# A change to a kernel

A Trainium2 kernel in Tile. Each change is traced through the code before it is run; then its result is given, and at the end why.

## The inputs

From the reference program:

~~~python
D_MODEL = 1024
BATCH = 1
SEQ = 1024
DEPTH = 2
DEC_BATCH = 1
DEC_SEQ = 32
PAST_LEN = 256
CHUNK = 64
N_MIXERS = 2
N_RET_LAYERS = (DEPTH + 1) // 2
N_GLA_LAYERS = DEPTH // 2
RET_HEADS = 4
RET_DK = D_MODEL // RET_HEADS
RET_DV = 2 * D_MODEL // RET_HEADS
RET_QK = RET_HEADS * RET_DK
RET_V = RET_HEADS * RET_DV
ROPE_BASE = 10000.0
GLA_HEADS = 4
GLA_DK = D_MODEL // 2 // GLA_HEADS
GLA_DV = D_MODEL // GLA_HEADS
GLA_QK = GLA_HEADS * GLA_DK
GLA_V = GLA_HEADS * GLA_DV
GLA_GATE_RANK = 16
GLA_TAU = 16.0
D_FF = 2816
CONV_W = 3
EPS = 1e-6
kernel_name = "hybrid_retention_gla_convffn_step"
_drawn_inputs = setup_inputs
def setup_inputs(seed: int = 0) -> dict:
    key = jax.random.key(seed)
    ks = jax.random.split(key, 24)
    nrm = lambda k, shape, s: jax.random.normal(k, shape, dtype=jnp.float32) * s
    D = D_MODEL
    return {
        "x_prompt": nrm(ks[0], (BATCH, SEQ, D), 1.0),
        "x_sample": nrm(ks[1], (DEC_BATCH, DEC_SEQ, D), 1.0),
        "state_ret": nrm(ks[2], (N_RET_LAYERS, DEC_BATCH, RET_HEADS, RET_DK, RET_DV), 0.5),
        "state_gla": nrm(ks[3], (N_GLA_LAYERS, DEC_BATCH, GLA_HEADS, GLA_DK, GLA_DV), 0.5),
        "cache_conv": nrm(ks[4], (DEPTH, DEC_BATCH, CONV_W - 1, 2 * D_FF), 1.0),
        "norm_mix": 1.0 + nrm(ks[5], (DEPTH, D), 0.02),
        "norm_ffn": 1.0 + nrm(ks[6], (DEPTH, D), 0.02),
        "norm_final": 1.0 + nrm(ks[7], (D,), 0.02),
        "ret_w_in": nrm(ks[8], (N_RET_LAYERS, D, 2 * RET_QK + 2 * RET_V), D ** -0.5),
        "ret_gn_g": 1.0 + nrm(ks[9], (N_RET_LAYERS, RET_HEADS, RET_DV), 0.02),
        "ret_w_out": nrm(ks[10], (N_RET_LAYERS, RET_V, D), RET_V ** -0.5),
        "gla_w_in": nrm(ks[11], (N_GLA_LAYERS, D, 2 * GLA_QK + 2 * GLA_V + GLA_GATE_RANK), D ** -0.5),
        "gla_w_a2": nrm(ks[12], (N_GLA_LAYERS, GLA_GATE_RANK, GLA_QK), GLA_GATE_RANK ** -0.5),
        "gla_b_a": nrm(ks[13], (N_GLA_LAYERS, GLA_QK), 0.01),
        "gla_norm_g": 1.0 + nrm(ks[14], (N_GLA_LAYERS, GLA_HEADS, GLA_DV), 0.02),
        "gla_w_out": nrm(ks[15], (N_GLA_LAYERS, GLA_V, D), GLA_V ** -0.5),
        "ffn_w_up": nrm(ks[16], (DEPTH, D, 2 * D_FF), D ** -0.5),
        "ffn_conv_w": nrm(ks[17], (DEPTH, CONV_W, 2 * D_FF), CONV_W ** -0.5),
        "ffn_conv_b": nrm(ks[18], (DEPTH, 2 * D_FF), 0.01),
        "ffn_w_down": nrm(ks[19], (DEPTH, D_FF, D), D_FF ** -0.5),
    }
def setup_inputs(seed=0):
    import zlib
    import numpy as np
    out = dict(_drawn_inputs(seed))
    spreads = {}
    factors = {'norm_final': 2.859,
     'ret_gn_g': 3.52,
     'gla_b_a': 8.0,
     'gla_norm_g': 6.459,
     'ffn_conv_b': 5.482}
    for name, (base, spread) in spreads.items():
        noise = np.random.default_rng([zlib.crc32(name.encode()), seed]).standard_normal(out[name].shape)
        drawn = base * np.exp(spread * noise) if base else spread * noise
        out[name] = __import__('jax').numpy.asarray(drawn.astype(out[name].dtype))
    for name, factor in factors.items():
        out[name] = (out[name] * factor).astype(out[name].dtype)
    return out
~~~

## The kernel

This version passes the check below. Parts that the changes do not touch are left out, as marked.

~~~python
from contextlib import ExitStack
import numpy as np
import concourse.bass as bass
import concourse.tile as tile
from concourse import mybir
from concourse._compat import with_exitstack
F32 = mybir.dt.float32
F32R = mybir.dt.float32r
U32 = mybir.dt.uint32
AF = mybir.ActivationFunctionType
ALU = mybir.AluOpType
PSUM = bass.MemoryType.PSUM
P = 128
D = 1024
KT = 8
TP = 1024
TS = 32
T = TP + TS
PAST = 256
CH = [(0, 352), (352, 352), (704, 352)]
TH = 264
CQ = [(c * TH, TH) for c in range(4)]
CM = [(0, 384), (384, 384), (768, 288)]
RH, RDK, RDV = 4, 256, 512
GH, GDK, GDV = 4, 128, 256
NF = 22
NUP = 44
NS = 16
NPAIR = 4
# ... lines 30 to 35 left out
    c0, n = CM[c]
# ... lines 37 to 44 left out
def trunk_kernel(ctx: ExitStack, tc: tile.TileContext, io):
    nc = tc.nc
    V, S, G, PE = nc.vector, nc.scalar, nc.gpsimd, nc.tensor
    def pool(name, bufs=1, **kw):
        return tc.tile_pool(name=name, bufs=bufs, reuse_waits="tile", **kw)
# ... lines 50 to 53 left out
    def const(name, shape, dt=F32, pl=None):
        t = (pl or cp).tile(shape, dt, tag=name, name=name)
        nc.sync.dma_start(t, io[name])
        return t
    def order(ins, after):
        tc.add_manual_dep(ins.ins, after.ins.name,
                          mybir.DependencyInfo(mybir.DependencyClass.NoSync,
                                               mybir.DependencyReason.DATA),
                          reason="activation tables")
    XA = bp.tile([P, 2 * KT * T], F32R, tag="XA", name="XA")
    xh, xl = [XA[:, j * KT * T:(j + 1) * KT * T].rearrange("p (k t) -> p k t", k=KT) for j in range(2)]
    R = bp.tile([P, T], F32, tag="R", name="R")
    rc = bp.tile([P, 12], F32, tag="rc", name="rc")
    gcol = const("gcol", [P, 5, KT])
# ... lines 68 to 70 left out
    def uid():
        cnt[0] += 1
        return cnt[0]
    def raw_tile(name):
        return wp.tile([P, D], F32, tag="raw", name=name, bufs=3)
    def w_tile(name):
        return wp.tile([P, D], F32R, tag="w", name=name, bufs=10)
    def load_w(src, dst=None, after=None):
        i = uid()
        raw = raw_tile(f"raw{i}")
        nc.sync.dma_start(raw, src)
        hi, lo = dst or (w_tile(f"whi{i}"), w_tile(f"wlo{i}"))
        ins = S.copy(hi, raw), V.tensor_tensor(lo, raw, hi.bitcast(F32), op=ALU.subtract)
        if after is not None:
            for a, b in zip(ins, after):
                order(a, b)
        return hi, lo
    ahead = {}
    def preload(*keys):
        for k in keys:
            ahead[k] = load_w(io[k[0]][k[1:]])
    def weights(*key):
        return ahead.pop(key) if key in ahead else load_w(io[key[0]][key[1:]])
    def proj(ps, w, c0, n):
        hi, lo = w
        for kt in range(KT):
            k = slice(kt * P, kt * P + P)
            rh = xh[:, kt, c0:c0 + n]
            PE.matmul(ps, hi[:, k], rh, start=kt == 0, stop=False)
            PE.matmul(ps, hi[:, k], xl[:, kt, c0:c0 + n], start=False, stop=False)
            mm = PE.matmul(ps, lo[:, k], rh, start=False, stop=kt == KT - 1)
        return mm
    sqb = [2]
    def sumsq(ss, kt, src, n, on_dve=False):
# ... lines 105 to 109 left out
        s_ = ss[kt % len(ss)]
# ... lines 111 to 119 left out
    def split_x(idx, src, kt, c0, n):
        g = gcol[:, idx, kt:kt + 1]
        ins = S.activation(xh[:, kt, c0:c0 + n], src, AF.Copy, scale=g)
        V.scalar_tensor_tensor(xl[:, kt, c0:c0 + n], src, g, xh[:, kt, c0:c0 + n].bitcast(F32),
                               op0=ALU.mult, op1=ALU.subtract)
        return ins
    last_r = [None]
    def rms_a(ss, c, ps, again=False, after=None):
# ... lines 128 to 132 left out
        for m in range(3):
            for s_ in ss:
                mm = PE.matmul(ps[:, m:m + 1], s_[:, m * P:m * P + P], ones[:, 0:1],
# ... lines 136 to 144 left out
        V.tensor_tensor(t_, r_, r_, op=ALU.mult)
        V.scalar_tensor_tensor(t_, t_, -0.5, m_, op0=ALU.mult, op1=ALU.mult)
        V.scalar_tensor_tensor(r_, t_, 1.5, r_, op0=ALU.add, op1=ALU.mult)
# ... lines 148 to 151 left out
    def rms_b(dg, c, ps, copy=True):
        c0, n = CM[c]
        mm = PE.matmul(ps[:, :n], ones, dg.rearrange("p m t -> p (m t)")[:, :n], start=True, stop=True)
# ... lines 155 to 157 left out
    def rms_row(ss, c0, n, ps, after=None, join=False):
# ... lines 159 to 162 left out
        ps = ps[:, :n]
        for j, s_ in enumerate(ss):
            mm = PE.matmul(ps, ones, s_[:, :n], start=j == 0, stop=j == len(ss) - 1)
# ... lines 166 to 173 left out
        V.tensor_tensor(t_, r_, r_, op=ALU.mult)
        V.scalar_tensor_tensor(t_, t_, -0.5, m_, op0=ALU.mult, op1=ALU.mult)
        V.scalar_tensor_tensor(r_, t_, 1.5, r_, op0=ALU.add, op1=ALU.mult)
# ... lines 177 to 183 left out
    def value_rows(ps, w, t0, xs):
        for kt in range(KT):
            hi, lo = w(kt)
            if t0 < TP:
# ... lines 188 to 190 left out
                PE.matmul(ps, xl[:, kt, t0:t0 + P], hi, start=False, stop=kt == KT - 1)
                continue
            if kt:
                PE.matmul(ps[:3 * TS], xs[:, kt, 0:3 * TS], lo, start=False, stop=False)
            PE.matmul(ps, xs[:, kt], hi, start=kt == 0, stop=kt == KT - 1)
            if kt == 0:
                PE.matmul(ps[:3 * TS], xs[:, kt, 0:3 * TS], lo, start=False, stop=False)
    def stack_left(dst, src, scale):
        a, b, c, d = [dst[j:j + TS] for j in range(0, P, TS)]
        S.activation(a, src, AF.Copy, scale=scale)
        V.scalar_tensor_tensor(b, src, scale, a.bitcast(F32), op0=ALU.mult, op1=ALU.subtract)
        S.activation(c, src, AF.Copy, scale=scale)
        S.activation(d, src, AF.Copy, scale=scale)
    def stack_v(dst, ps):
        l = slice(2 * TS, 3 * TS)
        return (S.activation(dst, ps, AF.Copy, scale=rc[:, 8:9]),
                V.scalar_tensor_tensor(dst[l], ps[l], rc[l, 8:9], dst[l].bitcast(F32),
# ... lines 208 to 214 stand in the diff
    gk = []
    def gla_constants(gp):
        ba = gp.tile([P, GH], F32, tag="ba", name="ba")
        smask = gp.tile([P, 384], F32, tag="smask", name="smask")
        dmask = gp.tile([P, P], F32, tag="dmask", name="dmask")
        lmask = gp.tile([P, 4, P // 2], U32, tag="lmask", name="lmask")
        wa = gp.tile([P, KT, 32], F32R, tag="wa", name="wa")
        w2s = gp.tile([96, GH * GDK], F32R, tag="w2s", name="w2s")
        gk.extend([ba, smask, dmask, lmask, wa, w2s])
# ... lines 224 to 227 left out
        war = raw_tile("war")[:, :P].rearrange("p (k a) -> p k a", k=KT)
        nc.sync.dma_start(war, io["w_ga"])
        S.copy(wa[:, :, 0:16], war)
        V.tensor_tensor(wa[:, :, 16:32], war, wa[:, :, 0:16].bitcast(F32), op=ALU.subtract)
        w2r = raw_tile("w2r")[:32, :GH * GDK]
        nc.sync.dma_start(w2r, io["w2s"])
# ... lines 234 to 239 stand in the diff
        nc.sync.dma_start(rg, io["w_dn"][l, p, q])
        nc.sync.dma_start(rv, io["w_dn"][l, p, q + NPAIR])
        a, b = slice(0, 512), slice(512, 1024)
        V.tensor_tensor(rv[:, a], rv[:, a], rv[:, b], op=ALU.add)
        V.tensor_tensor(rg[:, a], rv[:, a], rg[:, a], op=ALU.subtract)
        V.tensor_tensor(rg[:, b], rg[:, b], rg[:, a], op=ALU.subtract)
# ... lines 246 to 266 stand in the diff
            tcs = rk.tile([P, 2, 384], F32, tag="tcs", name=f"tc{i}")
            tsn = rk.tile([P, 2, 384], F32, tag="tsn", name=f"ts{i}")
            cb = cos[:, c0:c0 + n].unsqueeze(1).to_broadcast([P, 2, n])
# ... lines 270 to 280 stand in the diff
            for c, (c0, n) in enumerate(CM):
                xc = xp.tile([P, KT, 384], F32, tag="xc", name=f"xc{c0}")
                step = 2 if c == 0 else 8
                for kt in range(0, KT, step):
                    nc.sync.dma_start(xc[:, kt:kt + step, :n], io["xT"][:, kt:kt + step, c0:c0 + n])
                    if c == 0 and kt in (0, 6):
# ... lines 287 to 296 stand in the diff
                c0, n = CM[c]
                for kt in range(KT):
                    ins = split_x(0, xs[c][:, kt, :n], kt, c0, n)
                while copies:
                    order(copies.pop(), ins)
            def squares(c):
                stage[c] = new_ss(2)
                for kt in range(KT):
                    sumsq(stage[c], kt, xs[c][:, kt, :CM[c][1]], CM[c][1])
            def norm_first(c, after):
                stage[c] = rms_a(stage[c], c, rsm(f"pn{uid()}"), True, after)
            def norm_last(c, after):
                c0, n = CM[c]
# ... lines 310 to 316 stand in the diff
                mm = proj(ps[:, 0, :n], w01[0], c0, n)
# ... lines 318 to 324 stand in the diff
                    splits(c + 1)
                if c:
# ... lines 327 to 342 stand in the diff
            sl = rp.tile([P, 2, RDV], F32R, tag="Sl", name=f"Sl{i}", bufs=2)
# ... lines 344 to 359 stand in the diff
                i = uid()
                t0 = m * P
                L = P if m < 8 else TS
                c, off = m // 3, (m % 3) * P
                qv, kv = qs[c], ks[c]
                samp = m == 8
                li = 1 if samp else 0
                if m == 6:
                    s_in = raw_tile(f"S{i}").rearrange(
                        "p (d e) -> p d e", d=2)
                    nc.sync.dma_start(s_in, io["state_ret"][h].rearrange("(d p) e -> p d e", p=P))
                pss = pp.tile([P, 512], F32, tag="sm", name=f"pss{i}", bufs=2)
# ... lines 372 to 374 left out
                pm = rp.tile([P, P], F32, tag="pm", name=f"pm{i}", bufs=2)
                V.tensor_tensor(pm[:L, :L], pss[:L, :L], rmask[:L, h, :L], op=ALU.mult)
# ... lines 377 to 379 left out
                else:
                    pl = rp.tile([P, P], F32R, tag="pl", name=f"pl{i}", bufs=2)
                    S.copy(ph, pm)
                    V.tensor_tensor(pl, pm, ph.bitcast(F32), op=ALU.subtract)
                pk = pp.tile([P, 2, P], F32, tag="sm", name=f"pk{i}", bufs=2)
# ... lines 385 to 394 left out
                if m == 8:
                    st = s_in
# ... lines 397 to 425 left out
                pu = pp.tile([P, 2, RDV], F32, tag="pj", name=f"pu{i}", bufs=2)
# ... lines 427 to 438 left out
                sn = rp.tile([P, 2, RDV], F32, tag="S", name=f"Sn{i}", bufs=2)
                if cross:
                    V.scalar_tensor_tensor(sn, st, float(GAMMA[h] ** L), pu, op0=ALU.mult, op1=ALU.add)
                else:
                    S.copy(sn, pu)
                st = sn
                if m >= 7:
                    dst = io["o_ret_p"] if m == 7 else io["o_ret_s"]
                    nc.sync.dma_start(dst[h].rearrange("(d p) e -> p d e", p=P), sn)
                bs = rp.tile([P, 6], F32, tag="bs", name=f"bs{i}", bufs=2)
                mv = rp.tile([P, 2], F32, tag="mv", name=f"mv{i}", bufs=2)
                ab = rp.tile([P, 4], F32, tag="ab", name=f"ab{i}", bufs=2)
                V.bn_stats(bs[:L], po[:L])
                V.bn_aggr(mv[:L], bs[:L])
                V.tensor_scalar(ab[:L, 0:1], mv[:L, 1:2], rcol[:L, h, 3:4], EPS,
                                op0=ALU.mult, op1=ALU.add)
                S.activation(ab[:L, 1:2], ab[:L, 0:1], AF.Sqrt)
                V.reciprocal(ab[:L, 1:2], ab[:L, 1:2])
                V.tensor_tensor(ab[:L, 2:3], ab[:L, 1:2], rcol[:L, h, 2:3], op=ALU.mult)
                V.scalar_tensor_tensor(ab[:L, 3:4], mv[:L, 0:1], -1.0, ab[:L, 2:3],
                                       op0=ALU.mult, op1=ALU.mult)
# ... lines 460 to 469 stand in the diff
                    if end:
# ... lines 471 to 477 stand in the diff
                norm(rsm)
        tails.append(norm)
        es.close()
    def gla(closers):
        ba, smask, dmask, lmask, wa, w2s = gk
        es = ExitStack()
        g1 = es.enter_context(pool("g1"))
        pp = es.enter_context(pool("gps", space=PSUM))
        def t384(pl, tag, dt=F32, bufs=2, w=384):
            return pl.tile([P, w], dt, tag=tag, name=f"{tag}_{uid()}", bufs=bufs)
        wq, wk = {}, {}
        def groups_of(c):
            return [(0, 3, P)] if c < 2 else [(0, 2, P), (2, 3, TS)]
        def qk_products(h, c):
            c0, n = CM[c]
# ... lines 493 to 525 left out
        def weigh(h, c, bqk):
            b, q, k = bqk
            c0, n = CM[c]
            X = {}
# ... lines 530 to 561 left out
        def scores(h, c, w):
            q, k, X, qh, ql, kd, eL = w
# ... lines 564 to 609 left out
        wv = {}
# ... lines 611 to 698 left out
            def finish():
                attend(2)
                for m0, m1, L in groups:
                    m_ = ss[:L, m0:m1, 1]
                    r_ = ss[:L, m0:m1, 2]
                    t_ = ss[:L, m0:m1, 3]
                    V.tensor_scalar(m_, ss[:L, m0:m1, 0], 1.0 / GDV, EPS, op0=ALU.mult, op1=ALU.add)
                    expln(t_, m_, AF.Ln)
                    expln(r_, t_, AF.Exp, scale=-0.5)
                    V.tensor_tensor(t_, r_, r_, op=ALU.mult)
                    V.scalar_tensor_tensor(t_, t_, -0.5, m_, op0=ALU.mult, op1=ALU.mult)
                    V.scalar_tensor_tensor(r_, t_, 1.5, r_, op0=ALU.add, op1=ALU.mult)
                    for mi in range(m0, m1):
                        V.tensor_scalar(oraw[:L, mi], oraw[:L, mi], ss[:L, mi, 2:3], None, op0=ALU.mult)
# ... lines 713 to 736 left out
            ps = pp.tile([P, 512], F32, tag="pj", name=f"pa{c0}", bufs=2)
# ... lines 738 to 771 left out
    def run_tails(sm):
        while tails:
            tails.pop()(sm)
    def later(todo, k):
        for _ in range(min(k, len(todo))):
            todo.pop(0)()
    class Down:
# ... lines 779 to 793 left out
        def load(self, c, kt):
            if (c, kt) in self.ops:
                return
            c0, n = self.chunks[c]
            if kt not in self.keep:
                w = load_w(self.wsrc(kt))
            else:
                if kt not in self.kept:
                    self.kept[kt] = load_w(self.wsrc(kt), self.room("kw"))
                w = self.kept[kt]
            hr = self.room("hr")[:, :n]
            nc.sync.dma_start(hr, self.hsrc(kt)[:, c0:c0 + n])
            hh, hl = self.room("hh"), self.room("hl")
            S.copy(hh[:, :n], hr)
            V.tensor_tensor(hl[:, :n], hr, hh[:, :n].bitcast(F32), op=ALU.subtract)
            self.ops[c, kt] = w, (hh, hl)
        def run(self, room, evict, norm_a, norm_b, done, nxt=()):
            self.room = room
            nk, sm, keep = self.nk, self.sm, self.keep
            todo, ss, last = [], None, None
            for c, (c0, n) in enumerate(self.chunks):
# ... lines 815 to 822 left out
                def mm(i, nt):
                    if nt not in ps:
                        ps[nt] = sm("pd")
                    k = slice(nt * P, nt * P + P)
                    w, h = self.ops[c, kts[i]]
# ... lines 828 to 831 left out
                for i, kt in enumerate(kts):
                    self.load(c, kt)
                    if c == len(self.chunks) - 1 and i == nk - 3:
                        preload(*nxt)
                    if prev is None or i > J:
                        for nt in range(KT):
# ... lines 838 to 843 stand in the diff
                        for nt in range(KT - 1):
                            mm(i, nt)
                        if i == J - 1:
                            dg[0] = norm_a(c - 1, prev)
                    else:
                        first = 5 if norm_b else 3
                        for nt in range(first):
                            mm(i, nt)
                        if norm_b:
                            norm_b(c - 1, dg[0])
                        for k in range(J):
                            mm(k, KT - 1)
                        for nt in range(first, KT):
                            mm(i, nt)
# ... lines 858 to 864 stand in the diff
        rooms = [XA[:, o * sz:(o + 1) * sz] for o in range(8)] + [XB[:, o * sz:(o + 1) * sz] for o in range(6)]
        rooms = [r.rearrange("p (j k t) -> p j k t", j=2, k=4) for r in rooms]
        return [dict(zip(ORD, rooms[7 * s:7 * s + 7])) for s in range(2)]
    def x_sums(X, x1, x2):
        lo, hi = slice(0, 4), slice(4, 8)
        b11, b21, b12, b22 = x1[:, lo], x1[:, hi], x2 and x2[:, lo], x2 and x2[:, hi]
        def split(o, v):
            def run():
                S.copy(X[o][:, 0], v)
                V.tensor_tensor(X[o][:, 1], v, X[o][:, 0].bitcast(F32), op=ALU.subtract)
            return run
        def minus(d, a, b):
            return lambda: V.tensor_tensor(d, a, b, op=ALU.subtract)
        if x2 is None:
            return [split(1, b11), split(2, b21)]
# ... lines 880 to 918 stand in the diff
            self.l, self.X, self.sm, self.room, self.early = l, X, sm, room, early
            self.stg = [AR[:, o:o + KT * TH].rearrange("p (k t) -> p k t", k=KT) for o in SX]
            self.out = [AR[:, o:o + 4 * TH] for o in (0, 4 * TH)]
            self.res = [AR[:, o:o + 4 * TH] for o in (8288, 8288 + 4 * TH)]
            self.W, self.todo = {}, []
        def staged(self, p, s, j):
            c0 = CQ[2 * s + j][0]
            nc.sync.dma_start(self.stg[j], scr_h[KT * p:KT * p + KT, :, c0:c0 + TH].rearrange("k p t -> p k t"))
        def operands(self, s):
            X = self.X[s]
            lo, hi = slice(0, 4), slice(4, 8)
            b11, b21, b12, b22 = [x[:, k] for x in self.stg for k in (lo, hi)]
            def split(o, v):
                def run():
                    S.copy(X[o][:, 0], v)
                    V.tensor_tensor(X[o][:, 1], v, X[o][:, 0].bitcast(F32), op=ALU.subtract)
                return run
            def minus(d, a, b):
                return lambda: V.tensor_tensor(d, a, b, op=ALU.subtract)
            self.todo += [split(1, b11), minus(b12, b12, b11), split(2, b21), split(5, b12), minus(b12, b22, b12),
                          split(6, b12), minus(b11, b12, b11), split(7, b11), minus(b21, b12, b21), split(4, b21),
                          split(3, b22)]
        def weights(self, p, q):
# ... lines 942 to 945 left out
            v, rv = w_tile(f"wv{uid()}"), raw_tile(f"rv{uid()}")
# ... lines 947 to 958 left out
        def run(self):
# ... lines 960 to 968 left out
            def snap(b):
                t = self.room("sn")
                S.copy(t, b)
                return t
            def one(u, m):
# ... lines 974 to 980 left out
                def put(j, half, op, t, b):
                    V.tensor_tensor(c[:, j, half * TH:half * TH + TH], t, b, op=op)
# ... lines 983 to 994 left out
            for n, u in enumerate(units):
                p, q, s = u
                order_ = (1, 2, 5, 6, 7, 4) if q == 0 else (1, 2, 6, 5, 7, 4)
                for i, m in enumerate(order_):
# ... lines 999 to 1002 left out
                    if u == (0, 1, 1) and i == 0:
                        while self.todo:
# ... lines 1005 to 1008 left out
                        self.early(i // 2)
                    one(u, m)
                    self.step()
                last = u
            one(last, 3)
    def ffn_up(l, X, todo, fc, sm, nxt, after):
# ... lines 1015 to 1043 stand in the diff
            parts = [(2 + t0, 0, TH)] if t0 + TH <= TP else [(2 + t0, 0, TP - t0), (TP + 4, TP - t0, TS)]
            for d, o, n in parts:
                V.tensor_tensor(u[:, d:d + n], t[:, o:o + n], b[:, o:o + n], op=op)
        def snap(b):
            t = room("sn")
            S.copy(t, b)
            return t
        def product(f, s, i, after):
            m = FIRST.get((f, s), ORD)[i]
            if i == 0:
                unit[f, s] = {}
                if s == 0:
                    u = U[f] = room("u").rearrange("p (j t) -> p j t", j=2)
                    G.memset(u[:, :, 0:2], 0.0)
                    for j in range(2):
                        G.tensor_copy(u[:, j, TP + 2:TP + 4], cc[:, j * NF + f])
# ... lines 1060 to 1075 left out
        seq = [(k, 0, k) for k in range(7 * NF)]
# ... lines 1077 to 1079 left out
        for n, (_, s, k) in enumerate(sorted(seq)):
# ... lines 1081 to 1090 left out
            mm = product(f, s, i, after)
            nxt.step()
            after = None
# ... lines 1094 to 1099 left out
    def second(l, scr, wg, wo, gncol, ntile, nxt):
        last = l == 1
        idx = 2 * l + 1
        es, en = ExitStack(), ExitStack()
        nps[0] = en.enter_context(pool(f"n{l}", side="right"))
        fp = es.enter_context(pool(f"f{l}", side="right"))
        pp = es.enter_context(pool(f"pps{l}", space=PSUM))
        def sm(name):
            return pp.tile([P, 512], F32, tag="ps", name=f"{name}{uid()}", bufs=8)
        gn = fp.tile([P, ntile], F32, tag="gn", name=f"gn{l}")
        nc.sync.dma_start(gn, gncol)
# ... lines 1111 to 1115 left out
        ear = ExitStack()
        AR = ear.enter_context(pool(f"ar{l}", side="right")).tile([P, 10408], F32, tag="AR", name=f"AR{l}")
        def rooms(**rings):
            at = dict.fromkeys(rings, 0)
            def room(name):
                home, offs, size = rings[name]
                o = offs[at[name] % len(offs)]
                at[name] += 1
                return home[:, o:o + size]
            return room
# ... lines 1126 to 1132 stand in the diff
            for c, (c0, n) in enumerate(CH):
                ps = sm("pg")
                proj(ps[:, :n], w, c0, n)
                V.tensor_tensor(sg[:, c0:c0 + n], ps[:, :n], R[:, c0:c0 + n], op=ALU.mult)
            run_tails(sm)
            S.activation(sg, sg, AF.Silu)
            V.scalar_tensor_tensor(sg, o, gn[:, f:f + 1], sg, op0=ALU.mult, op1=ALU.mult)
            nc.sync.dma_start(scr[f], sg)
        down = Down(NF - NS, lambda k: io["w_down"][l, k], lambda k: scr_h[NS + k], CM, scr_x, sm,
                    range(NF - NS), 3)
        with pool(f"xb{l}") as xbp:
            XB = xbp.tile([P, 48 * TH], F32R, tag="XB", name=f"XB{l}")
            X = x_room(XB)
            o = 8 * TH + 6 * D
            rest = rooms(xr=(AR, [0, 16 * TH, 8 * TH], 8 * TH), hr=ring(24 * TH, TH, 4),
                         kw=ring(8 * TH, 2 * D, 3, XB), hh=ring(o, TH, 8, XB), hl=ring(o + 8 * TH, TH, 8, XB))
# ... lines 1149 to 1156 left out
            def norm(c, ss, after=None):
                rms_row(ss, *CQ[c], sm("pn"), after, c < 3)
            first = []
            def done(c, xr):
                c0, n = CQ[c]
                out = []
                for kt in range(KT):
                    def run(kt=kt):
                        a = xr[:, kt]
                        V.scalar_tensor_tensor(a, a, gcol[:, idx, kt:kt + 1], R[:, c0:c0 + n],
                                               op0=ALU.mult, op1=ALU.mult)
# ... lines 1168 to 1173 left out
            d1 = Down(ntile, lambda k: io[wo][k], lambda k: scr[k], CQ, scr_x if l else io["xT"], sm,
                      range(2, 5), 4)
            ss, todo, xr = d1.run(droom, evict, norm, None, done)
            later(todo, len(todo))
            todo = [lambda after: norm(3, ss, after)] + done(3, xr)
# ... lines 1179 to 1182 left out
        def second_room(dp):
            kw = []
            rest = rooms(xr=ring(0, KT * 384, 2), hr=ring(6344, 384, 3), sq=ring(7496, 384, 6))
# ... lines 1186 to 1205 left out
        with pool("db") as dp:
# ... lines 1207 to 1212 left out
            ss, todo, xr = down.run(second_room(dp), evict,
# ... lines 1214 to 1222 left out
    def final_phase(down, room, sm):
# ... lines 1224 to 1239 left out
        def norm(c, ss):
            rms_row(ss, *CM[c], sm("pn"), None, c < 2)
        def scale(c, xr, kt):
            c0, n = CM[c]
            a = xr[:, kt:kt + 2]
            eng = G if c == 2 and kt == 6 else V
            eng.tensor_tensor(a, a, R[:, c0:c0 + n].unsqueeze(1).to_broadcast([P, 2, n]), op=ALU.mult)
            (S if c == 2 and kt % 4 else nc.sync).dma_start(io["o_y"][:, kt:kt + 2, c0:c0 + n], a)
        def done(c, xr):
            return [lambda kt=kt: scale(c, xr, kt) for kt in range(0, KT, 2)]
        ss, todo, xr = down.run(room, evict, norm, None, done)
# ... lines 1251 to 1253 left out
        for kt in (6, 0, 2, 4):
# ... lines 1255 to 1258 left out
def _constants():
# ... lines 1260 to 1266 left out
    rmask = np.zeros((P, RH, P), np.float64)
    rcol = np.zeros((P, RH, 4), np.float64)
# ... lines 1269 to 1283 left out
    sm = np.ones((P, 384), f)
# ... lines 1285 to 1287 left out
def _layout(inp):
# ... lines 1289 to 1302 left out
    qk = ktiles(w[:, :2048])
# ... lines 1304 to 1306 left out
    d["w_rg"] = ktiles(w[:, 4096:])
# ... lines 1308 to 1312 left out
    qk = ktiles(w[:, :1024])
# ... lines 1314 to 1320 left out
    d["w_go"] = asc(a["gla_w_out"][0].reshape(8, P, D))
    d["w_up"] = np.stack([ktiles(a["ffn_w_up"][l]) for l in range(2)])
    wd = a["ffn_w_down"]
    d["w_dn"] = np.stack([np.stack([ktiles(wd[l, D * p:D * p + D]) for p in range(2)]) for l in range(2)])
    d["w_down"] = asc(wd[:, NS * P:].reshape(2, NF - NS, P, D))
# ... lines 1326 to 1330 left out
_OUTS = {
    "o_y": (P, KT, T),
    "o_ret_p": (RH, RDK, RDV),
    "o_ret_s": (RH, RDK, RDV),
    "o_gla_p": (GH, GDK, GDV),
    "o_gla_s": (GH, GDK, GDV),
# ... lines 1337 to 1343 stand in the diff
    nc = _bacc.Bacc("TRN2", target_bir_lowering=False, num_devices=1, dynamic_dma_scratch_size=1024)
    arrays = _layout(inputs)
    io = {}
    for name, a in arrays.items():
        io[name] = nc.dram_tensor(name, a.shape, mybir.dt.from_np(a.dtype), kind="ExternalInput").ap()
    for name, shape in _OUTS.items():
        io[name] = nc.dram_tensor(name, shape, F32, kind="ExternalOutput").ap()
    for name, shape in _SCRATCH.items():
        io[name] = nc.dram_tensor(name, shape, F32, kind="Internal").ap()
# ... lines 1353 to 1355 left out
    y = r["o_y"].transpose(2, 1, 0).reshape(T, D)
# ... lines 1357 to 1367 left out
~~~

## The check

Each version is built for the chip and then run in the instruction-level simulator with its race detector on. The run must end, and the outputs must be finite and agree with the reference within bounds. A version can fail by a data race, a semaphore race, a deadlock, NaN or inf, wrong values, a read of memory that it has not written, or a refusal by the build. The simulator fills memory that was never written with NaN and refuses most reads of bytes that still belong to an earlier tile. Tile gives a tile its slot at its first write; tiles of one tag take their slots in the order in which the code first writes them, while other ready work may be reordered; a deadlock over slots is found when the kernel is built.

## Change 1, to the kernel above

~~~diff
--- before.py
+++ after.py
@@ -208,7 +208,7 @@
                                        op0=ALU.mult, op1=ALU.subtract))
     scr_o = [io["scr_or"], io["scr_og"]]
     scr_x = io["scr_x"]
-    scr_w = io["scr_w"]
+    scr_w, scr_g, scr_qk = io["scr_w"], io["scr_g"], io["scr_qk"]
     ident = cp.tile([P, P], F32, tag="ident", name="ident")
     def ones_ident():
         nc.sync.dma_start(ident, io["ident"])
@@ -234,6 +234,64 @@
         S.copy(w2s[0:32], w2r)
         S.copy(w2s[32:64], w2r)
         V.tensor_tensor(w2s[64:96], w2r, w2s[0:32].bitcast(F32), op=ALU.subtract)
+    ORD = (1, 2, 6, 5, 7, 4, 3)
+    def pair_weights(sa, sb):
+        rg, rv = raw_tile(f"rg{uid()}"), raw_tile(f"rv{uid()}")
+        nc.sync.dma_start(rg, sa)
+        nc.sync.dma_start(rv, sb)
+        a, b = slice(0, 512), slice(512, 1024)
+        def split(src, name):
+            h, l_ = w_tile(f"{name}h{uid()}"), w_tile(f"{name}l{uid()}")
+            S.copy(h, src)
+            V.tensor_tensor(l_, src, h.bitcast(F32), op=ALU.subtract)
+            return h, l_
+        g = split(rg, "wg")
+        V.tensor_tensor(rv[:, a], rv[:, a], rv[:, b], op=ALU.add)
+        V.tensor_tensor(rg[:, a], rv[:, a], rg[:, a], op=ALU.subtract)
+        V.tensor_tensor(rg[:, b], rg[:, b], rg[:, a], op=ALU.subtract)
+        v = w_tile(f"wv{uid()}")
+        S.copy(v[:, a], rv[:, b])
+        V.tensor_tensor(v[:, b], rv[:, b], v[:, a].bitcast(F32), op=ALU.subtract)
+        V.tensor_tensor(rv[:, b], rv[:, b], rg[:, a], op=ALU.subtract)
+        s2 = split(rg, "ws")
+        s1 = split(rv, "wt")
+        return {1: (g[0][:, a], g[1][:, a]), 2: (g[0][:, b], g[1][:, b]),
+                6: (s2[0][:, a], s2[1][:, a]), 3: (s2[0][:, b], s2[1][:, b]),
+                5: (s1[0][:, a], s1[1][:, a]), 7: (s1[0][:, b], s1[1][:, b]),
+                4: (v[:, a], v[:, b])}
+    def seven(m, d, w, x, sm, snap, put, after=None):
+        bank = {1: "a", 6: "a", 7: "a", 2: "b", 4: "b", 5: "c", 3: "c"}[m]
+        if bank not in d:
+            d[bank] = sm("pu")
+        ps = d[bank][:, :TH]
+        wh, wl = w[m]
+        x = x[m]
+        for kt in range(4):
+            k = slice(kt * P, kt * P + P)
+            mm = PE.matmul(ps, wh[:, k], x[:, 0, kt], start=m in (1, 2, 4, 5) and kt == 0, stop=False,
+                           skip_group_check=True)
+            if after is not None and kt == 0:
+                order(mm, after)
+            PE.matmul(ps, wh[:, k], x[:, 1, kt], start=False, stop=False, skip_group_check=True)
+            mm = PE.matmul(ps, wl[:, k], x[:, 0, kt], start=False, stop=kt == 3, skip_group_check=True)
+        if m == 1:
+            d[1] = snap(ps)
+        elif m == 2:
+            put(0, 0, ALU.add, d[1], ps)
+        elif m == 6:
+            d[2] = snap(ps)
+        elif m == 7:
+            d[3] = snap(ps)
+            put(1, 1, ALU.add, d[3], d["c"][:, :TH])
+            if 4 in d:
+                put(1, 0, ALU.subtract, d[3], d["b"][:, :TH])
+        elif m == 4:
+            d[4] = True
+            if 3 in d:
+                put(1, 0, ALU.subtract, d[3], ps)
+        elif m == 3:
+            put(0, 1, ALU.add, d[2], ps)
+        return mm
     def weight_sums_out(l, p, q):
         i = uid()
         rg, rv = raw_tile(f"pg{i}"), raw_tile(f"pv{i}")
@@ -246,21 +304,18 @@
         V.tensor_tensor(rv[:, b], rv[:, b], rg[:, a], op=ALU.subtract)
         nc.sync.dma_start(scr_w[l, p, q, 0], rg)
         nc.sync.dma_start(scr_w[l, p, q, 1], rv)
-    def retention():
+    def seven_order(n):
+        seq = [(k, 0, k) for k in range(7 * n)]
+        seq += [(k + 7.1 if k < 2 else 9.9 + 0.1 * k if k < 7 else max(k + 3.5, 7.3 + 0.6 * k)
+                 if k < 7 * n - 7 else k + 7, 1, k) for k in range(7 * n)]
+        return [(s_,) + divmod(k, 7) for _, s_, k in sorted(seq)]
+    def opening(cs):
         es = ExitStack()
-        pp = es.enter_context(pool("rps", space=PSUM))
+        pp = es.enter_context(pool("ops", space=PSUM))
         rk = es.enter_context(pool("rk"))
-        S.preload_act_table_set("sqrt_and_others")
+        cos, sin = cs
         def rsm(name):
             return pp.tile([P, 512], F32, tag="sm", name=name, bufs=2)
-        def rot_proj(w, c, last_norm=False):
-            c0, n = CM[c]
-            ps = pp.tile([P, 2, 512], F32, tag="pj", name=f"pj{uid()}", bufs=2)
-            for d in range(2):
-                mm = proj(ps[:, d, :n], w[d], c0, n)
-                if last_norm:
-                    (norm_last if d else norm_first)(2, mm)
-            return ps
         def rot(ps, c, j):
             i = uid()
             c0, n = CM[c]
@@ -270,11 +325,10 @@
             sb = sin[:, c0:c0 + n].unsqueeze(1).to_broadcast([P, 2, n])
             V.tensor_tensor(tcs[:, :, :n], ps[:, :, :n], cb, op=ALU.mult)
             V.tensor_tensor(tsn[:, :, :n], ps[:, :, :n], sb, op=ALU.mult)
-            q = (rp if j else rk).tile([P, 2, 384], F32, tag=f"qk{j}", name=f"qk{i}", bufs=3)
-            G.tensor_tensor(q[:, 0, :n], tcs[:, 0, :n], tsn[:, 1, :n], op=ALU.subtract)
-            G.tensor_tensor(q[:, 1, :n], tsn[:, 0, :n], tcs[:, 1, :n], op=ALU.add)
-            return q
-        last_v = [None]
+            q = rk.tile([P, 2, 384], F32, tag="qk", name=f"qk{i}", bufs=2)
+            V.tensor_tensor(q[:, 0, :n], tcs[:, 0, :n], tsn[:, 1, :n], op=ALU.subtract)
+            V.tensor_tensor(q[:, 1, :n], tsn[:, 0, :n], tcs[:, 1, :n], op=ALU.add)
+            nc.sync.dma_start(scr_qk[0, j, :, :, c0:c0 + n].rearrange("d p t -> p d t"), q[:, :, :n])
         xs, w01 = [], []
         sqb[0] = 4
         with pool("x0", bufs=3, side="right") as xp, pool("x0n", side="right") as nps[0]:
@@ -287,10 +341,8 @@
                         w01.append(load_w(io["w_rqk"][0, kt // 6]))
                 xs.append(xc)
             ones_ident()
-            cos = const("cos", [P, T], pl=rk)
-            sin = const("sin", [P, T], pl=rk)
-            rmask = const("rmask", [P, RH, P], pl=rk)
-            rcol = const("rcol", [P, RH, 4], pl=rk)
+            nc.sync.dma_start(cos, io["cos"])
+            nc.sync.dma_start(sin, io["sin"])
             qs0 = []
             stage, copies = {}, []
             def splits(c):
@@ -310,7 +362,7 @@
                 order(rms_b(stage[c], c, rsm(f"pr{uid()}")), after)
                 V.tensor_tensor(cos[:, c0:c0 + n], cos[:, c0:c0 + n], R[:, c0:c0 + n], op=ALU.mult)
                 V.tensor_tensor(sin[:, c0:c0 + n], sin[:, c0:c0 + n], R[:, c0:c0 + n], op=ALU.mult)
-                qs0[c] = rot(qs0[c], c, 0)
+                rot(qs0[c], c, 0)
             splits(0)
             for c, (c0, n) in enumerate(CM):
                 ps = pp.tile([P, 2, 512], F32, tag="pj", name=f"pj{uid()}", bufs=2)
@@ -318,7 +370,7 @@
                 if c:
                     norm_first(c - 1, mm)
                 mm = proj(ps[:, 1, :n], w01[1], c0, n)
-                q = rk.tile([P, 2, 384], F32, tag="qk0", name=f"qk{uid()}", bufs=3)
+                q = rk.tile([P, 2, 384], F32, tag="q0", name=f"q0{uid()}", bufs=3)
                 copies.append(S.copy(q[:, :, :n], ps[:, :, :n]))
                 qs0.append(q)
                 if c < 2:
@@ -327,16 +379,151 @@
                     norm_last(c - 1, mm)
                 squares(c)
             wk = [load_w(io["w_rqk"][0, 2 + d]) for d in range(2)]
-            ahead_k = [(wk, rot_proj(wk, 0, True))]
+            ps = pp.tile([P, 2, 512], F32, tag="pj", name=f"pj{uid()}", bufs=2)
+            c0, n = CM[0]
+            norm_first(2, proj(ps[:, 0, :n], wk[0], c0, n))
+            norm_last(2, proj(ps[:, 1, :n], wk[1], c0, n))
+            rot(ps, 0, 1)
         sqb[0] = 2
+        def rest(steps):
+            for c in (1, 2):
+                c0, n = CM[c]
+                ps = pp.tile([P, 2, 512], F32, tag="pj", name=f"pj{uid()}", bufs=2)
+                for d in range(2):
+                    proj(ps[:, d, :n], wk[d], c0, n)
+                    later(steps, 4)
+                rot(ps, c, 1)
+            es.close()
+        return rest
+    def pairs_phase(cs, xp, finish):
+        es = ExitStack()
+        cos, sin = cs
+        x4 = XA.rearrange("p (j k t) -> p j k t", j=2, k=KT)
+        lo, hi = slice(0, 4), slice(4, 8)
+        sz = KT * TH
+        XS = xp.tile([P, 6 * sz], F32R, tag="XS", name="XS")
+        rooms = [XS[:, o * sz:(o + 1) * sz].rearrange("p (j k t) -> p j k t", j=2, k=4) for o in range(6)]
+        X = []
+        for s in range(2):
+            a, b = [slice(t, t + TH) for t in (CQ[2 * s][0], CQ[2 * s + 1][0])]
+            X.append({1: x4[:, :, lo, a], 2: x4[:, :, hi, a], 3: x4[:, :, hi, b]})
+        for m in (6, 5, 7, 4):
+            X[0][m] = rooms.pop(0)
+        for m in (7, 4):
+            X[1][m] = rooms.pop(0)
+        X[1][6] = x4[:, :, lo, CQ[1][0]:CQ[1][0] + TH]
+        X[1][5] = x4[:, :, lo, CQ[3][0]:CQ[3][0] + TH]
+        sp = es.enter_context(pool("stg", side="right"))
+        steps = []
+        def operands(s):
+            c0 = CQ[2 * s][0]
+            st = sp.tile([P, KT, 2 * TH], F32, tag="st", name=f"st{s}")
+            steps.append(lambda: nc.sync.dma_start(st, io["xT"][:, :, c0:c0 + 2 * TH]))
+            b11, b21, b12, b22 = [st[:, k, j * TH:j * TH + TH] for j in range(2) for k in (lo, hi)]
+            def scale(kt):
+                return lambda: S.activation(st[:, kt], st[:, kt], AF.Copy, scale=gcol[:, 0, kt:kt + 1])
+            def split(o, v):
+                def run():
+                    S.copy(X[s][o][:, 0], v)
+                    V.tensor_tensor(X[s][o][:, 1], v, X[s][o][:, 0].bitcast(F32), op=ALU.subtract)
+                return run
+            def minus(d, a, b):
+                return lambda: V.tensor_tensor(d, a, b, op=ALU.subtract)
+            steps.extend([scale(kt) for kt in range(KT)])
+            steps.extend([minus(b12, b12, b11), minus(b22, b22, b12), split(6, b22), split(5, b12),
+                          minus(b11, b22, b11), split(7, b11), minus(b21, b22, b21), split(4, b21)])
+        operands(0)
+        later(steps, 9)
+        finish(steps)
+        later(steps, len(steps))
+        operands(1)
+        later(steps, 9)
+        pp = es.enter_context(pool("pgs", space=PSUM))
+        up = es.enter_context(pool("pgu"))
+        gn = up.tile([P, 16], F32, tag="gn", name="gnr")
+        nc.sync.dma_start(gn, io["rgn"])
+        def sm(name):
+            return pp.tile([P, 512], F32, tag="ps", name=f"{name}{uid()}", bufs=8)
+        def snap(b):
+            t = up.tile([P, TH], F32, tag="sn", name=f"sn{uid()}", bufs=6)
+            S.copy(t, b)
+            return t
+        todo = [("g", i) for i in range(8)]
+        for n, hj in enumerate([(h, j) for h in range(1, RH) for j in range(2)]):
+            todo.insert(2 * n + 1, ("qk",) + hj)
+        W, unit, U = {}, {}, {}
+        def load(f):
+            kind, *key = todo[f]
+            if kind == "g":
+                src = [io["w_rg"][2 * key[0] + j] for j in range(2)]
+            else:
+                src = [io["w_rqk"][key[0], 2 * key[1] + j] for j in range(2)]
+            W[f] = pair_weights(*src)
+        def leave(f, s):
+            kind, *key = todo[f]
+            c0, n = CQ[2 * s][0], 2 * TH
+            u = U.pop((f, s))
+            def wide(row):
+                return row[:, c0:c0 + n].unsqueeze(1).to_broadcast([P, 2, n])
+            if kind == "g":
+                V.tensor_tensor(u, u, wide(R), op=ALU.mult)
+                S.activation(u, u, AF.Silu)
+                for j in range(2):
+                    i = 2 * key[0] + j
+                    S.activation(u[:, j], u[:, j], AF.Copy, scale=gn[:, i:i + 1])
+                i = 2 * key[0]
+                dst = scr_g[i:i + 2, :, c0:c0 + n]
+            else:
+                v = up.tile([P, 2, n], F32, tag="rv", name=f"rot{uid()}")
+                V.tensor_tensor(v, u, wide(sin), op=ALU.mult)
+                V.tensor_tensor(u, u, wide(cos), op=ALU.mult)
+                V.tensor_tensor(u[:, 0], u[:, 0], v[:, 1], op=ALU.subtract)
+                V.tensor_tensor(u[:, 1], u[:, 1], v[:, 0], op=ALU.add)
+                dst = scr_qk[key[0], key[1], :, :, c0:c0 + n]
+            nc.sync.dma_start(dst.rearrange("d p t -> p d t"), u)
+        load(0)
+        for s, f, i in seven_order(len(todo)):
+            m = ORD[i]
+            if s == 0 and i == 2 and f + 1 < len(todo):
+                load(f + 1)
+            if i == 0:
+                unit[f, s] = {}
+                U[f, s] = up.tile([P, 2, 2 * TH], F32, tag="u", name=f"u{uid()}", bufs=3)
+            def put(j, half, op, t, b):
+                V.tensor_tensor(U[f, s][:, j, half * TH:half * TH + TH], t, b, op=op)
+            seven(m, unit[f, s], W[f], X[s], sm, snap, put)
+            if i == 6:
+                leave(f, s)
+            later(steps, 1)
+        es.close()
+    def refill(pl):
+        for j in (1, 3):
+            c0 = CQ[j][0]
+            for kt in (0, 2):
+                st = raw_tile(f"xq{uid()}")[:, :2 * TH].rearrange("p (k t) -> p k t", k=2)
+                nc.sync.dma_start(st, io["xT"][:, kt:kt + 2, c0:c0 + TH])
+                for k in range(2):
+                    split_x(0, st[:, k], kt + k, c0, TH)
+    def retention():
+        S.preload_act_table_set("sqrt_and_others")
+        with pool("cs") as cp_:
+            cs = [cp_.tile([P, T], F32, tag=n, name=n) for n in ("cos", "sin")]
+            finish = opening(cs)
+            with pool("xsum", side="right") as xp:
+                pairs_phase(cs, xp, finish)
+        es = ExitStack()
+        pp = es.enter_context(pool("rps", space=PSUM))
         rp = es.enter_context(pool("rp"))
-        def rotary(h, j):
-            if h == 0:
-                w, ps = ahead_k.pop()
-            else:
-                w = [load_w(io["w_rqk"][h, 2 * j + d], None, (d or j) and last_v[0] or None) for d in range(2)]
-                ps = None
-            return [rot(ps if ps and c == 0 else rot_proj(w, c), c, j) for c in range(3)]
+        rmask = const("rmask", [P, RH, P], pl=rp)
+        rcol = const("rcol", [P, RH, 4], pl=rp)
+        last_v = [None]
+        def rsm(name):
+            return pp.tile([P, 512], F32, tag="sm", name=name, bufs=2)
+        def heads_of(h, j, c):
+            c0, n = CM[c]
+            q = rp.tile([P, 2, 384], F32, tag=f"qk{j}", name=f"qk{uid()}", bufs=3)
+            nc.sync.dma_start(q[:, :, :n], scr_qk[h, j, :, :, c0:c0 + n].rearrange("d p t -> p d t"))
+            return q
         def split_state(st):
             i = uid()
             sh = rp.tile([P, 2, RDV], F32R, tag="Sh", name=f"Sh{i}", bufs=2)
@@ -344,16 +531,16 @@
             S.copy(sh, st)
             V.tensor_tensor(sl, st, sh.bitcast(F32), op=ALU.subtract)
             return sh, sl
+        refill(rp)
         xs = sample_x(rp)
         for h in range(RH):
-            qs = rotary(h, 0) if h else qs0
-            ks = rotary(h, 1)
+            qs, ks = {}, {}
             wv = [load_w(io["w_rv"][h, t]) for t in range(4)]
             st = None
             norm = None
-            if h == RH - 1:
-                preload(("w_rg", 0))
             for m in range(9):
+                if m % 3 == 0:
+                    ks[m // 3], qs[m // 3] = [heads_of(h, j, m // 3) for j in (1, 0)]
                 if 1 <= m <= 4:
                     j = 4 * h + m - 1
                     weight_sums_out(j // 8, j // 4 % 2, j % 4)
@@ -460,10 +647,14 @@
                 end = samp and h == RH - 1
                 if end:
                     on = w_tile(f"on{i}").bitcast(F32)
+                    sg = w_tile(f"sg{i}").bitcast(F32)[:, :RDV]
                 else:
                     on = rp.tile([P, RDV], F32, tag="on", name=f"on{i}", bufs=2)
+                    sg = rp.tile([P, RDV], F32, tag="sg", name=f"sg{i}", bufs=3)
+                sg = sg.rearrange("p (e t) -> p e t", e=4)
+                nc.sync.dma_start(sg[:, :, :L], scr_g[4 * h:4 * h + 4, :, t0:t0 + L].rearrange("e p t -> p e t"))
                 S.activation(on[:L, :RDV], po[:L], AF.Identity, scale=ab[:L, 2:3], bias=ab[:L, 3:4])
-                def norm(sm, i=i, on=on, L=L, t0=t0, h=h, end=end):
+                def norm(sm, i=i, on=on, sg=sg, L=L, t0=t0, h=h, end=end):
                     pt = sm(f"pt{i}").rearrange("p (e t) -> p e t", e=4)
                     for e in range(4):
                         PE.transpose(pt[:, e, :L], on[:L, e * P:e * P + P], ident[:L, :L])
@@ -471,7 +662,7 @@
                         ot = on[:, RDV:].rearrange("p (e t) -> p e t", e=4)
                     else:
                         ot = rp.tile([P, 4, P], F32, tag="ot", name=f"ot{i}", bufs=2)
-                    S.copy(ot[:, :, :L], pt[:, :, :L])
+                    V.tensor_tensor(ot[:, :, :L], pt[:, :, :L], sg[:, :, :L], op=ALU.mult)
                     nc.sync.dma_start(scr_o[0][4 * h:4 * h + 4, :, t0:t0 + L].rearrange("e p t -> p e t"),
                                       ot[:, :, :L])
             if h < RH - 1:
@@ -838,6 +1029,8 @@
                             mm(i, nt)
                             if i == nk - 1:
                                 evict(c, nt, xr[:, nt], ps[nt][:, :n], ss)
+                        if c == 0 and i == 0:
+                            run_tails(lambda name: sm(name))
                         later(todo, 3 if nk > 8 else 6)
                         continue
                     if i < J:
@@ -858,7 +1051,6 @@
                         todo.extend(done(c - 1, last))
                 last = xr
             return ss, todo, xr
-    ORD = (1, 2, 6, 5, 7, 4, 3)
     FIRST = {(0, 1): (1, 2, 5, 6, 7, 4, 3), (1, 0): (1, 2, 6, 4, 5, 7, 3)}
     def x_room(XB):
         sz = 8 * TH
@@ -880,39 +1072,6 @@
         return ([minus(b12, b12, b11), split(5, b12)],
                 [split(3, b22), minus(b22, b22, b12), split(6, b22),
                  minus(b11, b22, b11), split(7, b11), minus(b21, b22, b21), split(4, b21)])
-    def seven(m, d, w, x, sm, snap, put, after=None):
-        bank = {1: "a", 6: "a", 7: "a", 2: "b", 4: "b", 5: "c", 3: "c"}[m]
-        if bank not in d:
-            d[bank] = sm("pu")
-        ps = d[bank][:, :TH]
-        wh, wl = w[m]
-        x = x[m]
-        for kt in range(4):
-            k = slice(kt * P, kt * P + P)
-            mm = PE.matmul(ps, wh[:, k], x[:, 0, kt], start=m in (1, 2, 4, 5) and kt == 0, stop=False,
-                           skip_group_check=True)
-            if after is not None and kt == 0:
-                order(mm, after)
-            PE.matmul(ps, wh[:, k], x[:, 1, kt], start=False, stop=False, skip_group_check=True)
-            mm = PE.matmul(ps, wl[:, k], x[:, 0, kt], start=False, stop=kt == 3, skip_group_check=True)
-        if m == 1:
-            d[1] = snap(ps)
-        elif m == 2:
-            put(0, 0, ALU.add, d[1], ps)
-        elif m == 6:
-            d[2] = snap(ps)
-        elif m == 7:
-            d[3] = snap(ps)
-            put(1, 1, ALU.add, d[3], d["c"][:, :TH])
-            if 4 in d:
-                put(1, 0, ALU.subtract, d[3], d["b"][:, :TH])
-        elif m == 4:
-            d[4] = True
-            if 3 in d:
-                put(1, 0, ALU.subtract, d[3], ps)
-        elif m == 3:
-            put(0, 1, ALU.add, d[2], ps)
-        return mm
     SX = (2 * (T + 2), 2 * (T + 2) + KT * TH)
     class Pieces:
         def __init__(self, l, X, AR, sm, room, early):
@@ -1015,29 +1174,7 @@
         cw, cc, cst, room = fc
         W, U, unit = {}, {}, {}
         def weight_sums(f):
-            rg, rv = raw_tile(f"rg{uid()}"), raw_tile(f"rv{uid()}")
-            nc.sync.dma_start(rg, io["w_up"][l, f])
-            nc.sync.dma_start(rv, io["w_up"][l, NF + f])
-            a, b = slice(0, 512), slice(512, 1024)
-            def split(src, name):
-                h, l_ = w_tile(f"{name}h{uid()}"), w_tile(f"{name}l{uid()}")
-                S.copy(h, src)
-                V.tensor_tensor(l_, src, h.bitcast(F32), op=ALU.subtract)
-                return h, l_
-            g = split(rg, "wg")
-            V.tensor_tensor(rv[:, a], rv[:, a], rv[:, b], op=ALU.add)
-            V.tensor_tensor(rg[:, a], rv[:, a], rg[:, a], op=ALU.subtract)
-            V.tensor_tensor(rg[:, b], rg[:, b], rg[:, a], op=ALU.subtract)
-            v = w_tile(f"wv{uid()}")
-            S.copy(v[:, a], rv[:, b])
-            V.tensor_tensor(v[:, b], rv[:, b], v[:, a].bitcast(F32), op=ALU.subtract)
-            V.tensor_tensor(rv[:, b], rv[:, b], rg[:, a], op=ALU.subtract)
-            s2 = split(rg, "ws")
-            s1 = split(rv, "wt")
-            W[f] = {1: (g[0][:, a], g[1][:, a]), 2: (g[0][:, b], g[1][:, b]),
-                    6: (s2[0][:, a], s2[1][:, a]), 3: (s2[0][:, b], s2[1][:, b]),
-                    5: (s1[0][:, a], s1[1][:, a]), 7: (s1[0][:, b], s1[1][:, b]),
-                    4: (v[:, a], v[:, b])}
+            W[f] = pair_weights(io["w_up"][l, f], io["w_up"][l, NF + f])
         def put(f, j, s, half, op, t, b):
             u = U[f][:, j]
             t0 = (2 * s + half) * TH
@@ -1126,7 +1263,7 @@
         def ring(o, size, bufs, home=AR):
             return home, [o + i * size for i in range(bufs)], size
         gt = rooms(o=ring(0, T, 3), sg=ring(3 * T, T, 3))
-        for f in range(ntile):
+        for f in range(ntile if l else 0):
             w = weights(wg, f)
             o, sg = gt("o"), gt("sg")
             nc.sync.dma_start(o, scr[f])
@@ -1337,7 +1474,7 @@
     "o_conv": (2, P, NUP, 4),
 }
 _SCRATCH = {"scr_or": (16, P, T), "scr_og": (8, P, T), "scr_h": (NF, P, T), "scr_x": (P, KT, T),
-            "scr_w": (2, 2, NPAIR, 2, P, D)}
+            "scr_w": (2, 2, NPAIR, 2, P, D), "scr_g": (16, P, T), "scr_qk": (RH, 2, 2, P, T)}
 def kernel(**inputs):
     import concourse.bacc as _bacc
     from concourse.bass_utils import run_bass_kernel_spmd as _run
~~~

### Trace

1. Hunks in order.
 - Names `scr_g` and `scr_qk` are added.
 - `ORD`, `pair_weights` (tags `raw` 3, `w` 10) and `seven` move up.
 - `opening` takes over rotary for head 0; `rot` runs on V and ends in DRAM `scr_qk`.
 - The k projection of chunk 0 becomes explicit; `rest` does chunks 1 and 2.
 - `pairs_phase` is new: `XS`, `st`, PSUM tag `ps` 8, tags `sn` 6, `u` 3, `rv` 1.
 - `refill` rewrites part of `XA`. Retention reads q, k from `scr_qk` and gates from `scr_g`.
 - The tail gains a second `w` tile, and `Down.run` calls `run_tails`.
 - The gate loop of `second` is skipped for l=0. `_SCRATCH` grows.

2. Moved code. Is every name bound before use? `ORD` and `seven` use only `TH`, `PE`, `order`. `later`, `tails` and `sample_x` are bound in the enclosing function before `retention` runs, provided the calls stand at the end (left out). `weight_sums` now passes the same two sources. Closed.

3. Operand algebra. `Pieces.operands` gives 5 = b12−b11, 6 = b22−5, 7 = 6−b11, 4 = 6−b21, 3 = b22, 1 = b11, 2 = b21. The new steps form b12−b11, then b22−b12, `split(6, b22)`, `split(5, b12)`, `b22-b11`, `b22-b21`: the same. Operands 1, 2, 3 come from `XA`, already scaled by `gcol[:, 0]`; the staged tile is scaled by the same column. Each value agrees.

4. Overwritten `XA`. `X[1][6]` takes lo rows at columns 264..527 and `X[1][5]` lo rows at 792..1055. Does another operand read them? `X[0]` reads lo 0..263 and hi 0..527; `X[1]` reads lo 528..791 and hi 528..1055. Only `rest`'s projections read the overwritten columns, and they are traced before `operands(1)`, so Tile orders that reuse. `refill` restores j=1,3 and kt 0..3, precisely those blocks, with `split_x(0, ...)`, before `sample_x(rp)`. Closed.

5. Step counts. `operands(s)` adds 1 DMA + 8 scales + 8 others = 17. `later(steps, 9)` leaves 8; `finish` drains them. For s=1 one step follows each product. `split(6)` is the third and `split(4)` the eighth; position 7.1 is the ninth product, and the first s=1 product needing a new operand is at 10.1. Every write precedes its read in the trace. `st` has one slot, and the second `st` is first written only after all readers of the first are traced.

6. `w` slots, first trips. `load(0)` takes 7 slots, and `load(1)` (s=0, f=0, i=2) takes gh, gl, v: 10. The s2 pair of f=1 waits for g of f=0, last used by (s=1, f=0) at 8.1; it is needed at 9. The s1 pair is needed at 10.0, where `ORD` gives m=5; `ffn_up` uses `FIRST` there to put m=4 first, and `pairs_phase` does not. s1 of f=0 is still needed by (s=1) products m=5 at 10.2 and m=7 at 10.3. Is this a cycle?

7. Following it. Bank "c" of (f=1, s=0) is first written at 10.0, before bank "c" of (f=0, s=1) at 10.2, so in the tag order the latter cannot go first. Thus m=5 and m=3 of (f=0, s=1) wait. But m=6, m=7 and m=4 of that unit use banks "a" and "b", already written, and their operands exist; they are other ready work. After m=4, v of f=0 is released. That one slot goes to s1h of f=1. The first matmul `PE.matmul(ps, wh[:, k], x[:, 0, kt], ...)` needs only s1h, so bank "c" of (1, 0) is first written. Then bank "c" of (0, 1) may be written, its m=5 runs, s1 of f=0 is released, and s1l of f=1 gets a slot. The wait resolves, though narrowly.

8. Middle and last trips. For f=1, s=1 the positions are 11.5, 12.1, 12.7, 13.5, 14.5, 15.5, 16.5. s1 of f=1 is free after 14.5; f=2 needs s1 at 17. g is free after 12.1 for m=6 at 16. The last f=13 has s=1 at 98..104 with no further load. No wait points backwards.

9. Other rings. PSUM: (0,0) uses three banks, freed by its reads after 6; the next units use six. `sn`: three per unit, two units, six slots. `u`: (f,0), (f,1), (f+1,0) are three. Each fits in first-write order.

10. Products leaving. `put` is called at once, so its late-bound `f, s` are right. Gate: `u*R`, Silu, then column i = 2*key+j of `gn`, as the old loop did per f. Rotation: u0·cos − u1·sin and u1·cos + u0·sin, with cos and sin already multiplied by R. `io["rgn"]` is a name whose definition is left out.

11. Producers of `scr_qk`. Head 0 q: three `rot(qs0[c], c, 0)`. Head 0 k: c=0 in `opening`, c=1,2 in `rest`. Heads 1..3: six entries in `todo`, over s=0,1, columns 0..1055. `scr_g` has eight entries of two rows, all 16. `heads_of(h, j, ...) for j in (1, 0)` assigns k, then q. All reads have a writer, and Tile tracks the tensors.

12. Tail. At h=3, m=8: 8 `wv` tiles + `on` + `sg` = 10 `w` slots, exactly enough; the old preload of `w_rg` is gone. In `d1`, c=0, i=0, the eight `pd` tiles are first written, then `pt` is the ninth of 8 slots. Does it block? It waits for an eviction of chunk 0. Chunk 0 needs columns 0..263 only, while the tail writes 1024..1055, and eight `w` slots remain for its weights. So chunk 0 ends, `pt` gets a bank, and chunk 3 reads afterwards. The multiply has one PSUM input and one SBUF input, legal for VectorE by the Trainium skill's PSUM page.

13. Space in `pairs_phase`, bytes per partition: `XA` 67584, `R` 4224, cos/sin 8448, `XS` 50688, `st` 16896, `sn` 6336, `u` 12672, `rv` 4224, `gn` 64, `raw` 12288, `w` 40960: 224384. With `rc`, `gcol`, `ident` and a `ones` of 512 about 225.6K. The skill's 224 KiB is 229376; the build line asks for a scratch of 1024, leaving 228352. About 2.7 KB remain; other constants are left out. While `rest` runs, `rk` holds 6144+6144+9216 = 21504, less than the 23296 of `pgu`. It fits on the printed lines.

14. Weighing. No fault is established. The riskiest place is m=5 of (f=1, s=0) with ten `w` slots, closed by the first matmul needing only `wh` after m=4 of (f=0, s=1) frees v. A slot deadlock there is the chief alternative, then space. The forecast is a pass.

Verdict before the run: it passes the check (chance of passing: 66 in 100).

### Result

The version passed the check.

## Why change 1 passed

A near version read memory that it had not written, or went out of bounds:

~~~text
RuntimeError: Attempt to read data for sbuf tensor XS_546 (id: 74) accessed memory that's potentially conflicting with
  - xc384_107 (line 336, id: 21)
~~~

From that version to this one:

~~~diff
--- before.py
+++ after.py
@@ -437,4 +437,6 @@
         finish(steps)
         later(steps, len(steps))
+        operands(1)
+        later(steps, 9)
         pp = es.enter_context(pool("pgs", space=PSUM))
         up = es.enter_context(pool("pgu"))
@@ -493,5 +495,5 @@
             if i == 6:
                 leave(f, s)
-            later(steps, 2)
+            later(steps, 1)
         es.close()
     def refill(pl):
~~~

The easiest break is the second group of operands for the seven products. For `s == 1`, `X[1][7]` and `X[1][4]` are rooms of `XS`. `X[1][6]` and `X[1][5]` are blocks of `XA` that still hold the plain scaled input. Only the steps made by `operands(1)` turn these four into the needed differences.

The call makes 17 steps. `later(steps, 9)` runs the load and the scalings, and `later(steps, 1)` after each product runs the remaining 8. They are done after the eighth product. Thirteen products precede position 10.1, where `X[1][6]` is first read, and the `XS` rooms are read later still.

The near version lacks that call, so `steps` is already empty in the product loop. Products 6 and 5 would take stale `XA` data. Product 7 is the first to read an unwritten `XS` room, on bytes earlier held by an `xc` tile. The message names `XS_546` and `xc384_107`; that product 7 was the reader is likely, since no instruction is named. The rule, from the message and the stated check, is that most reads of bytes of an earlier tile are refused before the new tile writes them. Changing the rate from 2 to 1 has no effect on the fault.

On a chip. No chip run of this version is shown, and a pass in the simulator leaves that open.

The trace in hindsight. The forecast was right. Step 5 decided it, by counting 17 steps, 8 left over, and the first need at 10.1; step 4 supports it by showing that the overwritten `XA` blocks serve no other operand and are restored by `refill`.

Step 4 is false in "Only `rest`'s projections read the overwritten columns". The chunk 0 k projections before `rest`, `proj(ps[:, 0, :n], wk[0], c0, n)` and its `wk[1]` partner, read columns 0 to 383, which include 264 to 383. The q projections of `opening`, `proj(ps[:, 1, :n], w01[1], c0, n)` and its `w01[0]` partner, read the overwritten columns as well, over all three chunks. All of these are traced before `operands(1)`, so its conclusion stands. Step 2 is also too narrow in "use only `TH`, `PE`, `order`": `seven` uses `P` and `ALU` too, which are bound at module level, so nothing is unbound.

The pass settles for the build the slot waits of steps 6, 7 and 12 and the space doubt of step 13. Steps 2, 10, 12 and 13 leaned partly on left-out lines.

To carry over. When operands are built by queued steps between products, count that each step is queued and drained before the first product that reads its room, including rooms that reuse blocks of an older tile.
